# Two-stream modulated transformer trunk followed by a recurrent-head block

A Trainium2 kernel in Tile, and a series of changes to it. Each change is traced through the code, then its result is given.

The kernel keeps 256 context and 256 latent tokens as eight feature tiles of 128 partitions and runs them through modulated norms, mixers and gated feed-forward layers, then through a second block with recurrent heads. Projection weights arrive by DMA in "wr" tiles, ScalarE and VectorE (or GpSimd) split them into a high and a low half, and each of their products is three matmuls into PSUM. Modulation vectors are computed in between: `queue` holds matrix-vector pieces for TensorE, and `queue2` holds VectorE pieces followed by a `total`; both use the single "G" buffer of PSUM. `bg` and `bg2` pop entries up to counted targets, and `ahead` and the prefetch in `bg2` load weights early. Dependencies between reads and writes are tracked automatically, and each tag's slots are handed out in the order of first writes.

## The inputs

The reference program's inputs, by name, type and shape:

~~~text
x: float32 [1, 256, 1024]
c: float32 [1, 1024]
ctx: float32 [1, 256, 1024]
c_ctx: float32 [1024]
w_ada: float32 [2, 1024, 9216]
b_ada: float32 [2, 9216]
norm_w: float32 [2, 3, 1024]
w_ffn1_in: float32 [2, 1024, 5632]
w_ffn1_out: float32 [2, 2816, 1024]
w_ffn2_in: float32 [2, 1024, 5632]
w_ffn2_out: float32 [2, 2816, 1024]
w_in: float32 [2, 1024, 1952]
q_norm_w: float32 [2, 256]
kv_norm_w: float32 [2, 128]
w_uq: float32 [2, 256, 768]
w_ukv: float32 [2, 128, 1024]
conv_w: float32 [2, 3, 512]
w_out: float32 [2, 1024, 1024]
final_norm_w: float32 [1024]
c_2: float32 [1, 1024]
ctx_2: float32 [1, 256, 1024]
c_ctx_2: float32 [1024]
w_mod_2: float32 [1, 1024, 6144]
b_mod_2: float32 [1, 6144]
norm1_w_2: float32 [1, 1024]
w_in_2: float32 [1, 1024, 4624]
mlstm_gate_b_2: float32 [1, 16]
mlstm_conv_w_2: float32 [1, 3, 3, 1024]
mlstm_norm_w_2: float32 [1, 512]
hgrn_lb_logits_2: float32 [2, 2, 512]
hgrn_norm_w_2: float32 [1, 512]
w_out_2: float32 [1, 1024, 1024]
norm2_w_2: float32 [1, 1024]
w_up_2: float32 [1, 1024, 5632]
ffn_conv_w_2: float32 [1, 3, 3, 5632]
w_down_2: float32 [1, 2816, 1024]
final_norm_w_2: float32 [1024]
~~~

## The kernel

This version passes the check below. Parts that the changes do not touch are left out, as marked.

~~~python
import math
from collections import deque
from contextlib import ExitStack
import numpy as np
import concourse.bass as bass
import concourse.tile as tile
from concourse import mybir
F32 = mybir.dt.float32
F32R = mybir.dt.float32r
I32 = mybir.dt.int32
U8 = mybir.dt.uint8
AF = mybir.ActivationFunctionType
ALU = mybir.AluOpType
AX = mybir.AxisListType
PSUM = bass.MemoryType.PSUM
P = 128
T = 256
D = 1024
KD = 8
FF = 2816
NF = 22
HEADS = 8
EPS = 1e-6
ATTN_SCALE = 1.0 / math.sqrt(96.0)
HEAD_SCALE = 128.0 ** -0.5
CHUNKS = [(0, 6), (6, 12), (12, 18), (18, 22)]
CTX = slice(0, T)
LAT = slice(T, 2 * T)
ALL = slice(0, 2 * T)
BOTH = [(CTX, 0), (LAT, 1)]
ONLY_LAT = [(LAT, 1)]
ONLY_CTX = [(CTX, 0)]
BIG = 1e30
PE_VECS = [(0, 2), (0, 7), (0, 8), (1, 4), (2, 1), (2, 2), (2, 3), (2, 4), (2, 5)]
DVE_VECS = [(0, 3, 2), (0, 4, 2), (0, 5, 2), (0, 6, 2), (1, 0, 2), (1, 1, 2), (1, 2, 2), (1, 3, 2),
            (1, 5, 1), (1, 6, 1), (1, 7, 1), (1, 8, 1), (2, 0, 2)]
def _fm(v):
    return np.moveaxis(np.asarray(v).reshape(-1, P), 1, 0)
class _Pack:
    def __init__(self):
        self.cols, self.at, self.n = [], {}, 0
    def add(self, name, a):
        a = np.ascontiguousarray(a, np.float32)
        assert a.shape[0] == P
        self.at[name] = (self.n, a.shape[1])
        self.cols.append(a)
        self.n += a.shape[1]
    def array(self):
        return np.concatenate(self.cols, axis=1)
def _ktiles(w):
    K, M = w.shape
    return np.ascontiguousarray(w.reshape(K // P, P, M // P, P).transpose(2, 1, 0, 3))
def _moving(w):
    return np.ascontiguousarray(w.reshape(4, 2, P, 512).transpose(0, 2, 1, 3))
def _gemv(w):
    return w.reshape(8, P, 8, 4, 32).transpose(0, 1, 3, 2, 4)
def _gemv_rows(w, rows):
    w = w.reshape(8, P, 2, 4, 4, 32)
    return w.transpose(*((2, 0) if rows == 2 else (0, 2)), 1, 4, 3, 5).reshape(8, 2, P, 512)
def _rope_tables():
    t = np.arange(T)
    inv = (10000.0 ** (-np.arange(0, 16, 2, dtype=np.float64) / 16)).astype(np.float32)
    ar = (t // 64).astype(np.float32)[None, :] * inv[:, None]
    ac = (t % 64).astype(np.float32)[None, :] * inv[:, None]
    cos = np.concatenate([np.cos(ar), np.cos(ar), np.cos(ac), np.cos(ac)], axis=0)
    sin = np.concatenate([-np.sin(ar), np.sin(ar), -np.sin(ac), np.sin(ac)], axis=0)
    return cos.astype(np.float32), sin.astype(np.float32)
_SWAP = np.concatenate([np.arange(8, 16), np.arange(0, 8), np.arange(24, 32), np.arange(16, 24)])
def _layout(a):
    a = {k: np.asarray(v) for k, v in a.items()}
    out = {}
    out["xT"] = np.ascontiguousarray(
        np.concatenate([a["ctx"][0], a["x"][0]], axis=0).T.reshape(KD, P, 2 * T))
    out["c2T"] = np.ascontiguousarray(a["ctx_2"][0].T.reshape(KD, P, T))
    pk = _Pack()
    out["cc"] = np.concatenate([np.stack([_fm(a["c_ctx"]), _fm(a["c"][0])], axis=2).reshape(P, 16),
                                np.stack([_fm(a["c_ctx_2"]), _fm(a["c_2"][0])], axis=2).reshape(P, 16)], axis=1)
    pk.add("ident", np.eye(P, dtype=np.float32))
    pk.add("norm_w", _fm(a["norm_w"]))
# ... lines 80 to 93 left out
    pk.add("final2_w", _fm(a["final_norm_w_2"]))
    gb = a["mlstm_gate_b_2"][0].reshape(4, 4)
    pk.add("gate_b", np.concatenate([np.tile(gb[i], 8) for i in (0, 2, 1, 3)])[:, None])
    pk.add("mconv", _fm(a["mlstm_conv_w_2"]))
# ... lines 98 to 105 left out
    for i in range(2):
# ... lines 107 to 113 left out
        out[f"win{i}"] = _ktiles(w)
        u = a["w_uq"][i].reshape(256, 8, 96)
        u = np.concatenate([u, u[:, :, 64:][:, :, _SWAP]], axis=2).reshape(256, 1024)
        out[f"wuq{i}"] = np.ascontiguousarray(u.reshape(2, P, 2, 4, P).transpose(2, 1, 3, 0, 4))
        kv = a["w_ukv"][i].reshape(128, 8, 128)
        out[f"wukv{i}"] = np.ascontiguousarray(
            np.concatenate([kv[:, :, :64].reshape(128, 512), kv[:, :, 64:].reshape(128, 512)], axis=1))
        out[f"wo{i}"] = _ktiles(a["w_out"][i])
    w = a["w_ada"][0][:, :2 * D].reshape(4, 2, P, 2, 2, 4, 4, 32)
    out["wstart"] = np.ascontiguousarray(w.transpose(4, 3, 0, 2, 1, 6, 5, 7)).reshape(2, 2, 4, P, 2, 4, P)
    vec = lambda li, v: (a["w_ada"][li] if li < 2 else a["w_mod_2"][0])[:, v * D:v * D + D]
    out["wvp"] = np.stack([_gemv(vec(li, v)) for li, v in PE_VECS])
# ... lines 126 to 128 left out
    g = np.concatenate([np.tile(g[:, i], (1, 8)) for i in (0, 2, 1, 3)], axis=1)
# ... lines 130 to 138 left out
class Trunk:
    def __init__(self, ctx, tc, aps, at):
        self.tc, self.nc, self.a, self.at = tc, tc.nc, aps, at
        pool = lambda name, bufs, **k: ctx.enter_context(tc.tile_pool(name=name, bufs=bufs, **k))
# ... lines 143 to 153 left out
        self.cc = self.cp.tile([P, 32], F32, name="cc")
        nc.sync.dma_start(out=self.cc, in_=aps["cc"])
        self.ones = self.cp.tile([P, T], F32, name="ones")
        nc.vector.memset(self.ones, 1.0)
        self.pk = self.cp.tile([P, aps["pk"].shape[1]], F32, name="pk")
        self.msk = self.cp.tile([P, 7, P], U8, name="msk")
        self.queue, self.loaded, self.queue2, self.loaded2 = deque(), deque(), deque(), deque()
    def constants(self):
        nc = self.nc
        n = self.at["lb"][0]
        nc.sync.dma_start(out=self.pk[:, :n], in_=self.a["pk"][:, :n])
        self.ident = self.col("ident", 0, P)
        return lambda: nc.sync.dma_start(out=self.pk[:, n:], in_=self.a["pk"][:, n:])
    def col(self, name, i=0, n=1):
        o, _ = self.at[name]
        return self.pk[:, o + i:o + i + n]
    def ps(self, tag="B"):
        return self.pp.tile([P, 512], F32, tag=tag, name="ps", bufs={"A": 4, "B": 2, "O": 1}[tag])
    def next_ps(self):
        self.turn += 1
        return "OAB"[self.turn % 3]
    def slot(self, shape, dt=F32, name="a", tag="a"):
        return self.ap.tile([P] + list(shape), dt, tag=tag, name=name, **({"bufs": 4} if tag == "e" else {}))
    def pair(self, tag="a"):
        return self.slot([2, 512], F32R, "pr", tag)
    def tb(self, n=512, name="tb"):
        return self.tmp.tile([P, n], F32, tag="t", name=name)
    def ub(self, name="ub"):
        return self.tmp.tile([P, 512], F32, tag="u", name=name, bufs=2)
    def sm(self, n, name="sm"):
        return self.small.tile([P, n], F32, tag="s", name=name)
    def acc(self):
        return self.accp.tile([P, 512], F32, tag="acc", name="acc")
    def raw(self, src, shape, tag="wr"):
        t = (self.wr if tag == "wr" else self.ap).tile([P] + list(shape), F32, tag=tag, name="wr")
        self.nc.sync.dma_start(out=t, in_=src)
        return t
    def weight(self, src, a, b, pool=False):
        return self.split_w(self.raw(src, [a, b]), a, b, pool)
    def split_w(self, raw, a, b, pool=False, tag="ws"):
        nc = self.nc
        w = (self.ws if tag == "ws" else self.ap).tile([P, 2, a, b], F32R, tag=tag, name="ws")
        nc.scalar.copy(w[:, 0], raw)
        (nc.gpsimd if pool else nc.vector).tensor_tensor(out=w[:, 1], in0=raw, in1=w[:, 0], op=ALU.subtract)
        return w
    def split(self, src, pr, sl):
        self.nc.scalar.copy(pr[:, 0, sl], src)
        self.nc.vector.tensor_tensor(out=pr[:, 1, sl], in0=src, in1=pr[:, 0, sl], op=ALU.subtract)
    def mm3(self, ps, sh, sl, mh, ml, start, stop):
        mm = self.nc.tensor.matmul
        mm(ps, sh, mh, start=start, stop=False)
        mm(ps, sh, ml, start=False, stop=False)
        mm(ps, sl, mh, start=False, stop=stop)
    def proj(self, h, w, sl, tag="B", hsl=None):
        ps = self.ps(tag)
        n = len(h)
        hsl = hsl or sl
        for k in range(n):
            self.mm3(ps[:, sl], w[:, 0, k, :], w[:, 1, k, :], h[k][:, 0, hsl], h[k][:, 1, hsl], k == 0, k == n - 1)
        return ps
    def proj_n(self, h, ws, sls, tags):
        pss = [self.ps(t) for t in tags]
        n = len(h)
        for sl in sls:
            for k0, k1 in ((0, n - 5), (n - 5, n)):
                order = [(k, i) for k in range(k0, k1) for i in range(len(ws))]
                for k, i in order if k0 == 0 else sorted(order, key=lambda o: o[1]):
                    w = ws[i]
                    self.mm3(pss[i][:, sl], w[:, 0, k, :], w[:, 1, k, :], h[k][:, 0, sl], h[k][:, 1, sl],
                             k == 0, k == n - 1)
        return pss
    def silu_c(self, name):
        nc = self.nc
        c32 = self.cp.tile([P, 2 * KD + 30], F32, name="c32_" + name)
        nc.vector.memset(c32, 0.0)
        o = 16 * (name == "c2")
        nc.scalar.activation(c32[:, :2 * KD], self.cc[:, o:o + 16], AF.Silu)
        return c32
    def modvec(self, c32, w, bias, out, then):
        nc = self.nc
        box = {}
        def load(k0, tag):
            return [self.raw(w[k].rearrange("p j f i -> p j (f i)"), [4, 256], tag) for k in (k0, k0 + 1)]
        def piece(k0, wts):
            if k0 == 0:
                box["ps"] = self.pp.tile([P, 256], F32, tag="G", name="pg", bufs=1)
            ps = box["ps"]
            for k, wt in zip((k0, k0 + 1), wts):
                for j in range(4):
                    nc.tensor.matmul(ps[32 * j:32 * j + 32], c32[:, 2 * k:2 * k + 32], wt[:, j, :],
                                     start=k == 0, stop=k == KD - 1)
            if k0 < KD - 2:
                return
            tr = self.tmp.tile([P, 256], F32, tag="g", name="gtr", bufs=1)
            nc.vector.transpose(out=tr, in_=ps)
            nc.vector.tensor_tensor(
                out=out, in0=tr.rearrange("p (f i) -> p f i", i=32)[:, :, 0:2],
                in1=bias().unsqueeze(2).to_broadcast([P, 8, 2]), op=ALU.add)
            then()
        for k in range(0, KD, 2):
            self.queue.append((lambda tag, k=k: load(k, tag), lambda wts, k=k: piece(k, wts)))
    def bg(self, n):
        while self.done < n and self.queue:
            self.done += 1
            load, piece = self.queue.popleft()
            piece(self.loaded.popleft() if self.loaded else load("wr"))
    def ahead(self, n):
        for load, _ in list(self.queue)[len(self.loaded):max(n - self.done, 0)]:
            self.loaded.append(load("a"))
    def modvec2(self, c32, w, rows, bias, out, then):
        nc = self.nc
        box = {}
        def load(i):
            ts = [self.ub("gw") for _ in range(2)]
            for j, t in enumerate(ts):
                nc.sync.dma_start(out=t, in_=w[i, j])
            return ts
        def piece(i, wts):
            i0 = i % 4 if rows == 2 else i
            if i0 == 0:
                box["acc"] = [self.acc() for _ in range(2)]
            for j, wt in enumerate(wts):
                for a, k, row in ([(0, 2 * i0 + j, 0), (1, 2 * i0 + j, 1)] if rows == 2 else [(j, i, 1)]):
                    acc, c = box["acc"][a], c32[:, 2 * k + row:2 * k + row + 1]
                    if k == 0:
                        nc.vector.tensor_scalar(out=acc, in0=wt, scalar1=c, scalar2=None, op0=ALU.mult)
                    else:
                        nc.vector.scalar_tensor_tensor(out=acc, in0=wt, scalar=c, in1=acc, op0=ALU.mult, op1=ALU.add)
        def total(half):
            ps = self.pp.tile([P, 256], F32, tag="G", name="pg", bufs=1)
            for a, acc in enumerate(box["acc"]):
                for j in range(4):
                    nc.tensor.matmul(ps[32 * j:32 * j + 32, a * P:a * P + P], self.ones[:, 0:32],
                                     acc[:, j * P:j * P + P], start=True, stop=True)
            tr = self.tmp.tile([P, 256], F32, tag="g", name="gtr", bufs=1)
            nc.vector.transpose(out=tr, in_=ps)
            tr = tr.rearrange("p (a f i) -> p f a i", a=2, i=32)
            b = bias()
            if rows == 2:
                o = slice(4 * half, 4 * half + 4)
                nc.vector.tensor_tensor(out=out[:, o], in0=tr[:, :, :, 0],
                                        in1=b[:, o].unsqueeze(2).to_broadcast([P, 4, 2]), op=ALU.add)
            else:
                for a in range(2):
                    o = slice(4 * a, 4 * a + 4)
                    nc.vector.tensor_tensor(out=out[:, o], in0=tr[:, :, a:a + 1, 0], in1=b[:, o].unsqueeze(2), op=ALU.add)
            if half or rows == 1:
                then()
        for i in range(8):
            self.queue2.append((lambda i=i: load(i), lambda wts, i=i: piece(i, wts)))
            if i == 7 or (i == 3 and rows == 2):
                self.queue2.append((None, lambda wts, i=i: total(i // 4 if rows == 2 else 0)))
    def bg2(self, n, last):
        first = True
        while self.done2 < n and self.queue2 and (first or self.queue2[0][0]):
            self.done2 += 1
            load, piece = self.queue2.popleft()
            first = False
            if load is None:
                piece(None)
                continue
            wts = self.loaded2.popleft() if self.loaded2 else load()
            piece(wts)
            for load, _ in list(self.queue2)[:min(2, last - self.done2)]:
                if load is not None:
                    self.loaded2.append(load())
                    break
    def modulations(self):
        nc = self.nc
        self.c32 = c32 = self.silu_c("c")
        cs = [c32, c32, self.silu_c("c2")]
        self.mod = [self.cp.tile([P, n, KD, 2], F32, name=f"mod{i}") for i, n in enumerate((9, 9, 6))]
        self.A = [self.cp.tile([P, n, KD, 2], F32, name=f"A{i}") for i, n in enumerate((3, 3, 2))]
        def vec(li, v, rs, add):
            out = self.mod[li][:, v, :, rs]
            def then():
                if v % 3 == 1:
                    w = (self.col("norm_w", 24 * li + 8 * (v // 3), 8) if li < 2 else
                         self.col("norm1_w" if v == 1 else "norm2_w", 0, 8))
                    self.gain(self.A[li][:, v // 3, :, rs], out, w)
                if li < 2 and v in (2, 8):
                    nc.vector.tensor_scalar(out=out, in0=out, scalar1=0.5, scalar2=None, op0=ALU.mult)
            add(lambda: self.col("b_ada", 72 * li + 8 * v, 8) if li < 2 else self.col("b_mod", 8 * v, 8), out, then)
        for i, (li, v) in enumerate(PE_VECS):
            vec(li, v, slice(0, 2), lambda *a, i=i, li=li: self.modvec(cs[li], self.a["wvp"][i], *a))
        for i, (li, v, rows) in enumerate(DVE_VECS):
            vec(li, v, slice(2 - rows, 2),
                lambda *a, i=i, li=li, rows=rows: self.modvec2(cs[li], self.a["wvd"][i], rows, *a))
    def gain(self, out, scale, w):
        self.nc.vector.scalar_tensor_tensor(out=out, in0=scale, scalar=1.0, in1=w.unsqueeze(2).to_broadcast(out.shape),
                                            op0=ALU.add, op1=ALU.mult)
    def sumsq(self, acc, src, sl, first, w=1.0, pool=False):
        nc = self.nc
        if first:
            nc.scalar.activation(acc[:, sl], src[:, sl], AF.Square, scale=w)
        else:
# ... lines 350 to 365 left out
    def rsmall(self, acc, n, sl):
# ... lines 367 to 370 left out
        for c in range(c0, c1):
            nc.tensor.matmul(ps[:, c - c0:c - c0 + 1], acc[:, c * P:c * P + P], self.ones[:, 0:1],
                             start=True, stop=True)
        ms = self.sm(nt, "ms")
        nc.vector.tensor_scalar(out=ms, in0=ps[:, :nt], scalar1=1.0 / n, scalar2=EPS, op0=ALU.mult, op1=ALU.add)
        return self.rsqrt_small(ms, nt)
    def spread(self, r, nt, sl):
        nc = self.nc
        dg = self.tb(512, "dg")
        nc.vector.tensor_tensor(out=dg[:, :nt * P].rearrange("p (c t) -> p c t", t=P),
                                in0=self.ident.unsqueeze(1).to_broadcast([P, nt, P]),
                                in1=r.unsqueeze(2).to_broadcast([P, nt, P]), op=ALU.mult)
        pr = self.ps("A")
        nc.tensor.matmul(pr[:, sl], self.ones[:, 0:P], dg[:, :nt * P], start=True, stop=True)
        return pr
    def rstat(self, acc, n, sl):
        return self.spread(self.rsmall(acc, n, sl), (sl.stop - sl.start) // P, sl)
    def modulate(self, h, x, r, A, sh, k, sl, s):
        nc = self.nc
        t = self.tb(512, "nt")
        nc.vector.scalar_tensor_tensor(out=t[:, sl], in0=x[k][:, sl], scalar=A[:, k, s:s + 1], in1=r[:, sl],
                                       op0=ALU.mult, op1=ALU.mult)
        nc.scalar.activation(h[k][:, 0, sl], t[:, sl], AF.Identity, bias=sh[:, k, s:s + 1])
        nc.vector.scalar_tensor_tensor(out=h[k][:, 1, sl], in0=t[:, sl], scalar=sh[:, k, s:s + 1],
                                       in1=h[k][:, 0, sl], op0=ALU.add, op1=ALU.subtract)
    def norms(self, x, A, sh, streams, each=None, bg=0, pre=None):
        acc = self.acc()
        if len(streams) > 1:
            self.ahead(bg)
        h, todo = [], []
        for i, (sl, s) in enumerate(streams):
            for m in range(KD):
                if each:
                    each(m, sl, s)
                self.sumsq(acc, x[m], sl, m == 0, pool=len(streams) > 1)
                if pre and i == len(streams) - 1 and m == 3:
                    self.pre = [self.weight(src, KD, P) for src in pre]
                    self.ahead(bg)
                if todo:
                    h.append(self.pair())
                    todo.pop(0)()
            r = self.rstat(acc, D, sl)
            todo = [lambda k=k, r=r, sl=sl, s=s: self.modulate(h, x, r, A, sh, k, sl, s) for k in range(KD)]
            if i == len(streams) - 1:
                self.bg(bg)
        for f in todo:
            if len(h) < KD:
                h.append(self.pair())
            f()
        return h
    def residual(self, ps, x, gate, m, streams):
        for sl, s in streams:
            self.nc.vector.scalar_tensor_tensor(out=x[m][:, sl], in0=ps[:, sl], scalar=gate[:, m, s:s + 1],
                                                in1=x[m][:, sl], op0=ALU.mult, op1=ALU.add)
    def down_group(self, src, k0, nk, m0, nm, pool=False):
        return self.split_w(self.raw_group(src, k0, nk, m0, nm), nm * nk, P, pool)
    def raw_group(self, src, k0, nk, m0, nm):
        raw = self.wr.tile([P, nm * nk, P], F32, tag="wr", name="wr")
        self.nc.sync.dma_start(out=raw.rearrange("p (m k) c -> p m k c", k=nk),
                               in_=src[m0:m0 + nm, :, k0:k0 + nk, :].rearrange("m p k c -> p m k c"))
        return raw
    def down(self, x, acts, w, j, m, sl, gate, streams, tag=None, hsl=None):
        ps = self.proj(acts, w[:, :, j:j + len(acts), :], sl, tag or self.next_ps(), hsl)
        self.residual(ps, x, gate, m, streams)
    def tail(self, x, acts, src, k0, gate, hsl=None, pool=False):
        nk = len(acts)
        nm = KD // nk
        ws = []
        for g in range(nk):
            if 2 * g < nk:
                w = self.down_group(src, k0, nk, nm * g, nm, pool)
                ws += [w[:, :, nk * i:nk * i + nk] for i in range(nm)]
            else:
                raw = self.raw_group(src, k0, nk, nm * g, nm)
                for i in range(0, nm, 4 // nk):
                    w = self.split_w(raw[:, nk * i:nk * i + 4], 4, P, pool, "a")
                    ws += [w[:, :, nk * j:nk * j + nk] for j in range(4 // nk)]
        return lambda m, sl, s: self.down(x, acts, ws[m], 0, m, sl, gate, [(sl, s)], hsl=hsl)
    def ffn(self, x, sl, ups, up, wo, gate, streams, bg=(0, 0), pool=0):
        pend, f, n0, d0 = [], 0, self.done, self.done2
        for c0, c1 in CHUNKS:
            acts = [self.pair("e" if i < 2 else "a") for i in range(c1 - c0)]
            while f < c1:
                n = ups(f)
                up(f, acts[f - c0:f - c0 + n])
                f += n
                while len(pend) >= max(c1 - f + 1, 1):
                    pend.pop(0)()
                self.bg(min(n0 + (bg[0] - n0) * f / CHUNKS[0][1], bg[0]))
                f0 = CHUNKS[0][1] if n0 < bg[0] else 0
                self.bg2(min(d0 + (bg[1] - d0) * max(f - f0, 0) / (NF - 2 - f0), bg[1]), bg[1])
            if c1 == NF:
                return self.tail(x, acts, wo, c0, gate, pool=pool)
            def one(m, c0=c0, c1=c1, acts=acts):
                w = self.weight(wo[m, :, c0:c1, :], c1 - c0, P, m < pool)
                self.down(x, acts, w, 0, m, sl, gate, streams)
            pend = [lambda m=m, one=one: one(m) for m in range(KD)]
    def swiglu(self, x, h, wi, wo, gate, streams, bg=(0, 0)):
        nc = self.nc
        sl = slice(streams[0][0].start, streams[-1][0].stop)
        def up(f, out):
            n = len(out)
            ws = self.pre if f == 0 else [self.weight(wi[f, u], KD, P) for u in range(2)]
            if f == 0 and self.begun:
                pss, self.begun = self.begun, None
                for ps, w in zip(pss, ws):
                    for k in range(4, KD):
                        self.mm3(ps, w[:, 0, k, :], w[:, 1, k, :], h[k][:, 0], h[k][:, 1], False, k == KD - 1)
            else:
                pss = self.proj_n(h, ws, [s[0] for s in streams] if f == 0 else [sl],
                                  ["A", "A", "B", "B"] if n == 2 else ["AAB"[f % 3]] * 2)
            for i, a in enumerate(out):
                sg = self.tb(512, "sg")
                nc.scalar.activation(sg[:, sl], pss[2 * i][:, sl], AF.Silu)
                nc.vector.tensor_tensor(out=sg[:, sl], in0=sg[:, sl], in1=pss[2 * i + 1][:, sl], op=ALU.mult)
                self.split(sg[:, sl], a, sl)
        return self.ffn(x, sl, lambda f: 2 if f == 0 else 1, up, wo, gate, streams, bg)
    def small_norm(self, src, n, nw, sl):
        nc = self.nc
        acc = self.acc()
        for i, s in enumerate(src):
            self.sumsq(acc, s, sl, i == 0)
        r = self.rstat(acc, n, sl)
        out = []
        for i, s in enumerate(src):
            t = self.tb(512, "nt")
            nc.vector.scalar_tensor_tensor(out=t[:, sl], in0=s[:, sl], scalar=nw[:, i:i + 1], in1=r[:, sl],
# ... lines 498 to 509 left out
    def mixer(self, li, x, h, gate, full):
# ... lines 511 to 514 left out
        W = lambda j: self.weight(win[j], KD, P)
# ... lines 516 to 549 left out
        def step(n=1):
            for _ in range(n):
                next(fill, None)
# ... lines 553 to 603 left out
        def weights(pr, tq):
            n = (2 if tq < 2 else 4) * P
            pes = []
            for hd in (2 * pr, 2 * pr + 1):
                S = self.ps("A")
# ... lines 609 to 661 left out
    def start(self):
# ... lines 663 to 665 left out
        for m in range(KD):
            t = self.xp.tile([P, 512], F32, tag="x", name="x")
# ... lines 668 to 673 left out
    def first_vector(self, half, v, tag):
# ... lines 675 to 677 left out
        ps = self.pp.tile([P, 256], F32, tag="G", name="pg", bufs=1) if tag == "G" else self.ps(tag)
# ... lines 679 to 684 left out
        tr = self.tmp.tile([P, 256], F32, tag="g", name="gtr", bufs=1)
# ... lines 686 to 692 left out
    def first_norm(self, x):
# ... lines 694 to 701 left out
        h = [self.pair() for _ in range(KD)]
        def half(k0):
            for k in range(k0, k0 + 4):
                for sl, s in BOTH:
                    self.modulate(h, x, r, self.A[0][:, 0], self.mod[0][:, 0], k, sl, s)
# ... lines 707 to 741 left out
    def lower_bound(self):
        nc = self.nc
        l0, l1 = self.col("lb", 0, 8), self.col("lb", 8, 8)
        c1 = self.cp.tile([P, 8], F32, name="c1")
# ... lines 746 to 753 left out
        nc.vector.tensor_tensor(out=c1, in0=e1, in1=mx, op=ALU.mult)
        nc.vector.tensor_scalar(out=c1, in0=c1, scalar1=1.0 - 2.0 ** -23, scalar2=0.5, op0=ALU.min, op1=ALU.mult)
        self.c1 = c1
    def dwconv(self, y, ps, name, stride, j, lat, ctx=None):
        nc = self.nc
        w = lambda dy, dx: self.col(name, (3 * (dy + 1) + dx + 1) * stride + j)
        sl = slice(ctx.start if ctx else lat.start, lat.stop)
        nc.scalar.activation(y[:, sl], ps[:, sl], AF.Identity, scale=w(0, 0))
        v = lambda t: t[:, lat].rearrange("p (r c) -> p r c", c=64)
        cut = lambda d, n: (slice(max(0, -d), n - max(0, d)), slice(max(0, d), n - max(0, -d)))
        for dy in (0, -1, 1):
            for dx in (0, -1, 1):
                if dy == 0 and dx == 0:
                    continue
                (ro, ri), (co, ci) = cut(dy, 4), cut(dx, 64)
                nc.vector.scalar_tensor_tensor(out=v(y)[:, ro, co], in0=v(ps)[:, ri, ci], scalar=w(dy, dx),
                                               in1=v(y)[:, ro, co], op0=ALU.mult, op1=ALU.add)
                if ctx and dy == 0:
                    co, ci = cut(dx, T)
                    nc.vector.scalar_tensor_tensor(out=y[:, ctx][:, co], in0=ps[:, ctx][:, ci], scalar=w(dy, dx),
                                                   in1=y[:, ctx][:, co], op0=ALU.mult, op1=ALU.add)
    def head_stat(self, ss, ht, hd):
        for q in range(2):
            sq = self.tb(P, "sq")
            self.nc.scalar.activation(sq, ht[:, q * P:q * P + P], AF.Square,
                                      accum_out=ss[:, 2 * hd + q:2 * hd + q + 1])
    def head_out(self, ss, ht, gates, nw, out):
# ... lines 781 to 786 left out
        for hd in range(4):
            pt = self.ps("A")
            for q in range(2):
                dg = self.tb(P, "dg")
                nc.vector.tensor_scalar(out=dg, in0=self.ident, scalar1=r[:, 2 * hd + q:2 * hd + q + 1],
                                        scalar2=None, op0=ALU.mult)
                nc.tensor.matmul(pt[:, q * P:q * P + P], ht[hd][:, q * P:q * P + P], dg, start=True, stop=True)
            g = self.tb(T, "hg")
            gates(g, pt[:, :T], hd)
            nc.scalar.activation(out[hd][:, 0], g, AF.Copy, scale=nwh[:, hd:hd + 1])
            nc.vector.scalar_tensor_tensor(out=out[hd][:, 1], in0=g, scalar=nwh[:, hd:hd + 1],
                                           in1=out[hd][:, 0], op0=ALU.mult, op1=ALU.subtract)
    def block2(self, x, each, rc):
        nc = self.nc
        tt, stt, ts = nc.vector.tensor_tensor, nc.vector.scalar_tensor_tensor, nc.vector.tensor_scalar
        mm, act = nc.tensor.matmul, nc.scalar.activation
        self.lower_bound()
        mod, A = self.mod[2], self.A[2]
        raw = self.raw(self.a["msk"], [7, P])
        nc.vector.tensor_copy(self.msk, raw)
        self.ahead(28)
        h = [self.pair() for _ in range(KD)]
        pc = self.spread(rc, 2, CTX)
        W = lambda j: self.weight(self.a["w2"][j], KD, P)
        acc, acc2 = self.acc(), self.acc()
        fw = self.col("final_w", 0, 8)
        for m in range(KD):
            each(m, LAT, 1)
            self.sumsq(acc, x[m], LAT, m == 0)
            self.sumsq(acc2, x[m], LAT, m == 0, fw[:, m:m + 1], pool=True)
            self.modulate(h, x, pc, A[:, 0], mod[:, 0], m, CTX, 0)
            if m == 3:
                ws = [W(j) for j in (0, 5, 6, 7)]
        self.bg(28)
        fA = self.cp.tile([P, KD, 2], F32, name="fA")
        tt(out=fA, in0=A[:, 0], in1=fw.unsqueeze(2).to_broadcast([P, KD, 2]), op=ALU.mult)
        ps = self.ps("A")
        for i, a_ in enumerate((acc, acc2)):
            for c in range(2):
                mm(ps[:, 2 * i + c:2 * i + c + 1], a_[:, T + c * P:T + c * P + P], self.ones[:, 0:1],
                   start=True, stop=True)
        ms = self.sm(4, "ms")
        ts(out=ms, in0=ps[:, 0:4], scalar1=1.0 / D, scalar2=None, op0=ALU.mult)
        ts(out=ms[:, 0:2], in0=ms[:, 0:2], scalar1=EPS, scalar2=None, op0=ALU.add)
        stt(out=ms[:, 2:4], in0=ms[:, 0:2], scalar=EPS, in1=ms[:, 2:4], op0=ALU.mult, op1=ALU.add)
        rr = self.rsqrt_small(ms, 4)
        dg = self.tb(512, "dg")
        tt(out=dg.rearrange("p (c t) -> p c t", t=P), in0=self.ident.unsqueeze(1).to_broadcast([P, 4, P]),
           in1=rr.unsqueeze(2).to_broadcast([P, 4, P]), op=ALU.mult)
        pr = self.ps("A")
        mm(pr, self.ones[:, 0:P], dg, start=True, stop=True)
        for k in range(KD):
            t = self.tb(512, "nt")
            stt(out=t[:, LAT], in0=x[k][:, LAT], scalar=fA[:, k, 1:2], in1=pr[:, LAT], op0=ALU.mult, op1=ALU.mult)
            act(h[k][:, 0, LAT], t[:, LAT], AF.Identity, bias=mod[:, 0, k, 1:2])
            stt(out=h[k][:, 1, LAT], in0=t[:, LAT], scalar=mod[:, 0, k, 1:2], in1=h[k][:, 0, LAT],
                op0=ALU.add, op1=ALU.subtract)
        for k in range(KD):
            stt(out=x[k][:, LAT], in0=x[k][:, LAT], scalar=fw[:, k:k + 1], in1=pr[:, CTX], op0=ALU.mult, op1=ALU.mult)
        b2 = Block2(self, x)
        first = self.proj_n(h, ws, [CTX, LAT], "AABB")
        b2.gates(first[0])
        for i in range(8):
            b2.z(first[i + 1] if i < 3 else self.proj(h, W(5 + i), ALL), i // 4, i % 4)
        for d in range(2):
            b2.decays(d)
# ... lines 853 to 857 left out
        W = lambda j, pool=False: self.weight(self.a["w2"][j], KD, P, pool)
        def values(which):
            pv = []
            def part(q):
                if q == 0:
                    pv.extend(self.ps(t) for t in "ABBO")
                w = self.weight(self.a["w2v"][which, q], 2, 512, True)
                for kk in range(2):
                    hk = h[2 * q + kk]
                    for j in range(4):
                        jj = slice(j * P, j * P + P)
                        self.mm3(pv[j], hk[:, 0, jj], hk[:, 1, jj], w[:, 0, kk], w[:, 1, kk],
                                 q == 0 and kk == 0, q == 3 and kk == 1)
                if q == 3:
                    b2.v(which, pv)
            return [lambda q=q: part(q) for q in range(4)]
        mk = [lambda hd=hd: b2.mk_(self.proj(h, W(13 + hd, True), ALL, "A"), hd) for hd in range(4)]
        mq = [lambda hd=hd: b2.mq_(self.proj(h, W(17 + hd), LAT, "A"), hd) for hd in range(4)]
        mo = [lambda hd=hd: b2.mo_(self.proj(h, W(21 + hd), LAT, "A"), hd) for hd in range(4)]
        hg = [lambda hd=hd: b2.hg_(self.proj(h, W(25 + hd), LAT, "A"), hd) for hd in range(4)]
        lv = [lambda i=i: b2.level(i) for i in range(9)]
        v0, v1 = values(0), values(1)
        order = [v0[0], lv[0], mk[0], v0[1], lv[1], mk[1], v0[2], lv[2], mk[2], v0[3], lv[3], mk[3],
                 v1[0], lv[4], mq[0], lv[5], v1[1], lv[6], mq[1], v1[2], lv[7], mq[2], lv[8], v1[3], mq[3]]
        for f in order:
            f()
        hl = slice(0, T)
        wo2 = self.a["wo2"]
        def out_h(g):
            w = self.down_group(wo2, 4, 4, 2 * g, 2)
            for i in range(2):
                self.down(x, b2.mix[4:], w, 4 * i, 2 * g + i, LAT, mod[:, 2], ONLY_LAT, "A", hl)
        b2.mlstm1(0)
        for hd in range(4):
            b2.hout(hd)
            hg[hd]()
        b2.mlstm1(1)
        mo[0]()
        b2.mlstm2(0)
        mo[1]()
        b2.finish_h()
        b2.mlstm1(2)
        mo[2]()
        b2.mlstm2(1)
        mo[3]()
        b2.mlstm1(3)
        out_h(0)
        b2.mlstm2(2)
        out_h(1)
        b2.mlstm2(3)
        out_h(2)
        out_h(3)
        self.bg(32)
        b2.finish_m()
        wup = self.a["wup"]
        h = self.norms(x, A[:, 1], mod[:, 3], ONLY_LAT, self.tail(x, b2.mix[:4], wo2, 0, mod[:, 2], hl),
                       36, pre=[wup[f, u] for f in range(2) for u in range(2)])
        def up(f, out):
            n = len(out)
            ws = self.pre if f == 0 else [self.weight(wup[f, u], KD, P, True) for u in range(2)]
            if n == 2:
                pss = self.proj_n(h, ws, [LAT], "AABB")
            else:
                pss = [self.proj(h, w, LAT, "AAB"[f % 3]) for w in ws]
            for i, a in enumerate(out):
                ys = []
                for gu in range(2):
                    y = self.tb(512, "y")
                    self.dwconv(y, pss[2 * i + gu], "fconv", 44, 22 * gu + f + i, LAT)
                    ys.append(y[:, LAT])
                act(ys[0], ys[0], AF.Silu)
                tt(out=ys[0], in0=ys[0], in1=ys[1], op=ALU.mult)
                self.split(ys[0], a, LAT)
# ... lines 931 to 941 left out
def _flat(t):
    return t.rearrange("p a b -> p (a b)")
class Block2:
    def __init__(self, t, x):
        self.t, self.nc, self.c1 = t, t.nc, t.c1
        self.mh, self.hh = [u[:, CTX] for u in x[:4]], [u[:, CTX] for u in x[4:]]
        self.ssm, self.ssh = (t.cp.tile([P, 8], F32, name=n) for n in ("ssm", "ssh"))
# ... lines 949 to 953 left out
    def gates(self, pg):
# ... lines 955 to 958 left out
        H, F, B = slice(0, 64), slice(0, 32), slice(32, 64)
        gi, gf = t.slot([2, 512], name="gi"), t.slot([2, 512], name="gf")
        ig, bs, lf, l2 = gi[:, 0], gi[:, 1], gf[:, 0], gf[:, 1]
        act(ig[H], pg[0:64], AF.Identity, bias=gb[0:64])
        act(lf[H], pg[64:128], AF.Identity, bias=gb[64:128])
        act(l2[H], lf[H], AF.Abs)
        act(l2[H], l2[H], AF.Tanh, scale=0.5)
        act(l2[H], l2[H], AF.Ln, scale=0.5, bias=0.5)
        stt(out=lf[H], in0=lf[H], scalar=0.0, in1=l2[H], op0=ALU.min, op1=ALU.add)
        rv = lambda u, sl: u[B, sl][:, ::-1]
        a, mx = ig, l2
# ... lines 970 to 994 left out
    def twice_silu(self, out, src):
        th = self.t.tb(512, "th")[:, :src.shape[-1]]
        self.nc.scalar.activation(th, src, AF.Tanh, scale=0.5)
        self.nc.vector.scalar_tensor_tensor(out=out, in0=th, scalar=1.0, in1=src, op0=ALU.add, op1=ALU.mult)
    def hq_(self, ps, hd):
        self.twice_silu(self.hq[:, hd], ps[:, LAT])
# ... lines 1001 to 1126 left out
    def mq_(self, ps, hd):
        t = self.t
        if hd % 2 == 0:
            u = t.ub("mq")
            self.mq += [u[:, CTX], u[:, LAT]]
        y = t.tb(512, "y")
        t.dwconv(y, ps, "mconv", 8, hd, LAT)
        self.twice_silu(self.mq[hd], y[:, LAT])
    def mo_(self, ps, hd):
        if hd == 0:
            self.mo = self.t.slot([4, T], name="mo")
        self.nc.scalar.activation(self.mo[:, hd], ps[:, LAT], AF.Tanh, scale=0.5)
    def hg_(self, ps, hd):
        if hd == 0:
            self.hg = self.t.slot([4, T], name="hg")
        self.twice_silu(self.hg[:, hd], ps[:, LAT])
    def mlstm1(self, hd):
        t, nc = self.t, self.nc
        stt = nc.vector.scalar_tensor_tensor
        mm, act = nc.tensor.matmul, nc.scalar.activation
        tri, cols = t.col("tri", 0, T), self.cols
        S = [t.ps("A"), t.ps("A")]
        for s in range(4):
            mm(S[s // 2][:, (s % 2) * T:(s % 2) * T + T], self.mk[hd][:, s * P:s * P + P], self.mq[hd],
               start=True, stop=True)
        pm = t.ps("O")
        self.w = getattr(self, "w", [])
        for d in range(2):
            row = 32 * d + hd
            mb = pm[:, d * T:d * T + T]
            mm(mb, t.ident[0:64, row:row + 1].to_broadcast([64, P]), self.mx[0:64], start=True, stop=True)
            w = t.slot([4, T], name="w", tag="e")
            ac = lambda s: cols[:, 64 * s + row:64 * s + row + 1]
            for s in range(2):
                act(w[:, s], mb, AF.Exp, scale=-1.0, bias=ac(s))
            for s in range(2):
                dg = slice(s * P, s * P + P)
                u = t.tb(P, "tr")
                stt(out=u, in0=mb[:, dg], scalar=ac(2 + s), in1=tri[:, d * P:d * P + P],
                    op0=ALU.subtract, op1=ALU.add)
                act(w[:, 2 + s, dg], u, AF.Exp, scale=-1.0)
            fs, ft = (0, slice(P, T)) if d == 0 else (1, slice(0, P))
            act(w[:, 2 + fs, ft], mb[:, ft], AF.Exp, scale=-1.0, bias=ac(2 + fs))
            sc = 0.25 * HEAD_SCALE
            stt(out=w[:, 0:2], in0=S[0].rearrange("p (a b) -> p a b", b=T), scalar=sc, in1=w[:, 0:2],
                op0=ALU.mult, op1=ALU.mult)
            for s in range(2):
                cs = slice(0, T) if s == fs else slice(s * P, s * P + P)
                stt(out=w[:, 2 + s, cs], in0=S[1][:, s * T:s * T + T][:, cs], scalar=sc, in1=w[:, 2 + s, cs],
                    op0=ALU.mult, op1=ALU.mult)
            self.w.append(w)
    def mlstm2(self, hd):
        t, nc = self.t, self.nc
        tt, stt, ts = nc.vector.tensor_tensor, nc.vector.scalar_tensor_tensor, nc.vector.tensor_scalar
        mm, cols, mv, ht = nc.tensor.matmul, self.cols, self.mv, self.mh[hd]
        nums = []
        for d in range(2):
            w, fs = self.w.pop(0), d
            pn = t.ps("B")
            for q in range(2):
                ss = [0, 1, 2 + q] + ([2 + fs] if q != fs else [])
                for i, s in enumerate(ss):
                    mm(pn[:, q * 130:q * 130 + 130], w[:, s, q * P:q * P + P], mv[s][:, hd, :],
                       start=i == 0, stop=i == len(ss) - 1)
            nums.append(pn)
        for q in range(2):
            for d in range(2):
                row = 32 * d + hd
                pn = nums[d]
                den = t.sm(2, "den")
                nc.vector.tensor_copy(den[:, 0:1], pn[:, q * 130 + P:q * 130 + P + 1])
                stt(out=den[:, 1:2], in0=den[:, 0:1], scalar=-1.0, in1=den[:, 0:1], op0=ALU.mult, op1=ALU.max)
                tt(out=den[:, 1:2], in0=den[:, 1:2], in1=cols[:, 256 + 64 * q + row:257 + 64 * q + row], op=ALU.max)
                nc.vector.reciprocal(den[:, 0:1], den[:, 1:2])
                if d == 0:
                    ts(out=ht[:, q * P:q * P + P], in0=pn[:, q * 130:q * 130 + P], scalar1=den[:, 0:1], scalar2=None,
                       op0=ALU.mult)
                else:
                    stt(out=ht[:, q * P:q * P + P], in0=pn[:, q * 130:q * 130 + P], scalar=den[:, 0:1], in1=ht[:, q * P:q * P + P],
                        op0=ALU.mult, op1=ALU.add)
        t.head_stat(self.ssm, ht, hd)
# ... lines 1208 to 1216 left out
    def finish_m(self):
        t, nc = self.t, self.nc
        t.head_out(self.ssm, self.mh, lambda g, pt, hd: nc.vector.scalar_tensor_tensor(
            out=g, in0=self.mo[:, hd], scalar=1.0, in1=pt, op0=ALU.add, op1=ALU.mult),
            t.col("mnorm", 0, 4), self.mix[:4])
def build(tc, aps, at):
    with ExitStack() as ctx:
        t = Trunk(ctx, tc, aps, at)
        t.block2(*t.layers())
def kernel(**inputs):
# ... lines 1227 to 1231 left out
    for name, v in arrays.items():
        ins[f"in_{name}"] = v
        aps[name] = nc.dram_tensor(f"in_{name}", v.shape, mybir.dt.from_np(v.dtype), kind="ExternalInput").ap()
    aps["out"] = nc.dram_tensor("out_0", (KD, P, T), F32, kind="ExternalOutput").ap()
# ... lines 1236 to 1241 left out
~~~

## The check

Each version is built for the chip and then run in the instruction-level simulator with its race detector on. The run must end, and the outputs must be finite and agree with the reference within bounds. A version can fail by a data race (a PSUM bank conflict among them), a semaphore race, a deadlock, NaN or inf, wrong values, a read of memory that it has not written, or a refusal by the build. The simulator fills memory that was never written with NaN and refuses most reads of bytes that still belong to an earlier tile. Tile gives a tile its slot at its first write; tiles of one tag take their slots in the order in which the code first writes them, while other ready work may be reordered; a deadlock over slots is found when the kernel is built.

## Change 1, to the kernel above

~~~diff
--- before.py
+++ after.py
@@ -304,11 +304,9 @@
             if i == 7 or (i == 3 and rows == 2):
                 self.queue2.append((None, lambda wts, i=i: total(i // 4 if rows == 2 else 0)))
     def bg2(self, n, last):
-        first = True
-        while self.done2 < n and self.queue2 and (first or self.queue2[0][0]):
+        while self.done2 < n and self.queue2:
             self.done2 += 1
             load, piece = self.queue2.popleft()
-            first = False
             if load is None:
                 piece(None)
                 continue
~~~

The change drops the `first` condition from `bg2`, so one call keeps popping `queue2` until `done2` reaches `n`, and a `total` entry may follow a piece in the same call. Two things are to be checked: whether each piece takes from `loaded2` the tiles of its own load, and whether `total` gets the one `"G"` buffer and reads `box["acc"]` before the next vector replaces it.

With `rows == 2` a vector puts four pieces, a total, four pieces and a total into `queue2`; with `rows == 1` it puts eight pieces and one total. Two totals never stand side by side. After each piece the prefetch looks at `min(2, last - self.done2)` entries and loads the first that has a load, which is the next piece, directly or behind one total. A total takes the `continue` and neither loads nor pops `loaded2`. So `loaded2` holds at most one pair, two "u" tiles for `bufs=2`, and the next piece pops that pair.

`total` is emitted while `box["acc"]` still names the pair its pieces filled; piece `i == 4` rebinds it afterwards, and each vector has its own `box`. Its matmuls write "G" and the transpose emitted right behind reads it, so the next total waits on nothing later in the code. In `ffn`, pending `bg` entries set `f0` to 6: `bg` reaches `bg[0]` by `f == 6`, and `bg2` moves from `f == 7`. The printed `bg` targets 28, 32 and 36 count whole four-entry vectors; where those passed to `ffn`, in lines left out, do so too, no group is open then.

Verdict: it passes the check.

Result: the version passed the check.

## Change 2, on top of change 1

~~~diff
--- before.py
+++ after.py
@@ -55,8 +55,8 @@
 def _gemv(w):
     return w.reshape(8, P, 8, 4, 32).transpose(0, 1, 3, 2, 4)
 def _gemv_rows(w, rows):
-    w = w.reshape(8, P, 2, 4, 4, 32)
-    return w.transpose(*((2, 0) if rows == 2 else (0, 2)), 1, 4, 3, 5).reshape(8, 2, P, 512)
+    w = w.reshape(8, P, 2, 512)
+    return (w.transpose(2, 0, 1, 3) if rows == 2 else w.transpose(0, 2, 1, 3)).reshape(8, 2, P, 512)
 def _rope_tables():
     t = np.arange(T)
     inv = (10000.0 ** (-np.arange(0, 16, 2, dtype=np.float64) / 16)).astype(np.float32)
@@ -282,21 +282,14 @@
         def total(half):
             ps = self.pp.tile([P, 256], F32, tag="G", name="pg", bufs=1)
             for a, acc in enumerate(box["acc"]):
-                for j in range(4):
-                    nc.tensor.matmul(ps[32 * j:32 * j + 32, a * P:a * P + P], self.ones[:, 0:32],
-                                     acc[:, j * P:j * P + P], start=True, stop=True)
-            tr = self.tmp.tile([P, 256], F32, tag="g", name="gtr", bufs=1)
-            nc.vector.transpose(out=tr, in_=ps)
-            tr = tr.rearrange("p (a f i) -> p f a i", a=2, i=32)
-            b = bias()
-            if rows == 2:
-                o = slice(4 * half, 4 * half + 4)
-                nc.vector.tensor_tensor(out=out[:, o], in0=tr[:, :, :, 0],
-                                        in1=b[:, o].unsqueeze(2).to_broadcast([P, 4, 2]), op=ALU.add)
-            else:
-                for a in range(2):
-                    o = slice(4 * a, 4 * a + 4)
-                    nc.vector.tensor_tensor(out=out[:, o], in0=tr[:, :, a:a + 1, 0], in1=b[:, o].unsqueeze(2), op=ALU.add)
+                for f in range(4):
+                    c = 2 * f + a if rows == 2 else 4 * a + f
+                    nc.tensor.matmul(ps[:, c:c + 1], acc[:, f * P:f * P + P], self.ones[:, 0:1], start=True, stop=True)
+            o = out[:, 4 * half:4 * half + 4] if rows == 2 else out
+            n = 8 // rows
+            nc.vector.tensor_tensor(out=o, in0=ps[:, 0:8].rearrange("p (f r) -> p f r", r=rows),
+                                    in1=bias()[:, 4 * half:4 * half + n].unsqueeze(2).to_broadcast([P, n, rows]),
+                                    op=ALU.add)
             if half or rows == 1:
                 then()
         for i in range(8):
@@ -899,6 +892,7 @@
         b2.mlstm2(1)
         mo[3]()
         b2.mlstm1(3)
+        self.ahead(32)
         out_h(0)
         b2.mlstm2(2)
         out_h(1)
~~~

The change keeps the weight rows from `_gemv_rows` in natural column order, sums them in `total` by one-column matmuls without the transpose, and calls `self.ahead(32)` before `out_h(0)`. Two things are to be checked: whether column `c` of `ps` matches the feature and row written to `out`, and whether tag `"a"` has slots for the tiles in `loaded` until `self.bg(32)` consumes them.

With `reshape(8, P, 2, 512)` the 512 columns stay natural: column `f * P + m` is feature `m` of block `f` in its half. The matmul with `self.ones[:, 0:1]` sums over partitions and leaves that feature on partition `m` of column `c`. For two rows `c = 2 * f + a`, and `(f r)` with `r=2` reads block `f`, row `a`, into `out[:, 4 * half:4 * half + 4]`. For one row `4 * a + f` runs over blocks 0 to 7. The eight columns share a bank and each has `start=True`; the Trainium skill's page "PSUM — Partial Sum Buffer" says this clears written bits, not data, and no column is added to again.

`self.bg(28)` has brought `done` to 28, so `ahead(32)` loads four entries, eight "a" tiles. The eight pairs of `h` have their last readers in `hg` and `mo[3]`, above the new line, and free eight slots. `out_h` and `mlstm2` write no "a" tile. Each piece of `self.bg(32)` needs only its own two tiles, "G" and, at `k0 == 6`, "g", and `finish_m` writes `mix[:4]` behind them.

Verdict: it passes the check.

Result: the version passed the check.

## Change 3, to the kernel above

~~~diff
--- before.py
+++ after.py
@@ -901,17 +901,18 @@
         b2.mlstm2(1)
         mo[3]()
         b2.mlstm1(3)
+        self.ahead(92)
         out_h(0)
         b2.mlstm2(2)
         out_h(1)
         b2.mlstm2(3)
         out_h(2)
         out_h(3)
-        self.bg(32)
+        self.bg(92)
         b2.finish_m()
         wup = self.a["wup"]
         h = self.norms(x, A[:, 1], mod[:, 3], ONLY_LAT, self.tail(x, b2.mix[:4], wo2, 0, mod[:, 2], hl),
-                       36, pre=[wup[f, u] for f in range(2) for u in range(2)])
+                       96, pre=[wup[f, u] for f in range(2) for u in range(2)])
         def up(f, out):
             n = len(out)
             ws = self.pre if f == 0 else [self.weight(wup[f, u], KD, P, True) for u in range(2)]
~~~

The change adds `self.ahead(92)` before `out_h(0)` and raises the later `self.bg` target from 32 to 92 and the `norms` target from 36 to 96. Two things are to be checked: whether tag `"a"` has slots for every tile that `ahead` loads before `self.bg(92)` consumes them, and whether the vectors left in `queue` are complete before `norms` and `ffn` read `mod` and `A`.

`queue` gets nine `PE_VECS` vectors of four entries, 36 in all, and `self.bg(28)` has brought `done` to 28. The slice in `ahead(92)` ends with the queue: eight entries, 16 tiles of tag "a". The eight pairs of `h` have their last readers in `hg` and `mo[3]`, emitted above, so eight slots come free without later code. `out_h` and `mlstm2` write no "a" tile. A piece needs only its own two tiles, "G" and, at `k0 == 6`, "g", and its eight matmuls free both tiles, so loads 9 to 16 wait at most for pieces 1 to 4. `mix[:4]`, written in `finish_m`, comes later in the tag: it waits for the loads, and they do not wait for it.

`self.bg(92)` pops while `queue` has entries, so it runs all eight and `done` stops at 36. Those are (2, 4), whose `then` writes `A[:, 1]`, and (2, 5); (2, 3) was entries 25 to 28. All stand in the code before `norms` reads `A[:, 1]` and `mod[:, 3]`. In `norms`, `ahead` slices an empty list and `bg(96)` returns at once, so nothing is left for `ffn`.

Verdict: it passes the check.

Result: the version passed the check.

## Change 4, to the kernel above

~~~diff
--- before.py
+++ after.py
@@ -804,7 +804,8 @@
         mod, A = self.mod[2], self.A[2]
         raw = self.raw(self.a["msk"], [7, P])
         nc.vector.tensor_copy(self.msk, raw)
-        self.ahead(28)
+        self.bg(80)
+        self.ahead(84)
         h = [self.pair() for _ in range(KD)]
         pc = self.spread(rc, 2, CTX)
         W = lambda j: self.weight(self.a["w2"][j], KD, P)
@@ -817,7 +818,7 @@
             self.modulate(h, x, pc, A[:, 0], mod[:, 0], m, CTX, 0)
             if m == 3:
                 ws = [W(j) for j in (0, 5, 6, 7)]
-        self.bg(28)
+        self.bg(84)
         fA = self.cp.tile([P, KD, 2], F32, name="fA")
         tt(out=fA, in0=A[:, 0], in1=fw.unsqueeze(2).to_broadcast([P, KD, 2]), op=ALU.mult)
         ps = self.ps("A")
@@ -879,7 +880,8 @@
         v0, v1 = values(0), values(1)
         order = [v0[0], lv[0], mk[0], v0[1], lv[1], mk[1], v0[2], lv[2], mk[2], v0[3], lv[3], mk[3],
                  v1[0], lv[4], mq[0], lv[5], v1[1], lv[6], mq[1], v1[2], lv[7], mq[2], lv[8], v1[3], mq[3]]
-        for f in order:
+        for i, f in enumerate(order):
+            self.bg(84 + i // 3)
             f()
         hl = slice(0, T)
         wo2 = self.a["wo2"]
~~~

The change calls `self.bg(80)` early in `block2`, raises the next `ahead` and `bg` targets from 28 to 84, and calls `self.bg` before each step of `order`. Two things are to be checked: whether the pieces run by `self.bg(80)` find free `"wr"` and `"G"` slots there, and whether every vector in `queue` is complete before its reader, whichever call drains it.

`bg` loops `while self.done < n and self.queue`, and `queue` gets 9 × 4 = 36 entries in all, so the target 80 drains it and `done` ends at 36. An entry without preloaded tiles calls `load("wr")` for two tiles, and `piece` emits at once the eight matmuls that read them; each pair is freed by work already emitted. The `msk` tile in front is read by the `tensor_copy` just above. "G" is written from `k0 == 0` and read by the transpose emitted at `k0 == 6`. The queue ends on a fourth entry, so every group closes inside this call.

Afterwards `queue` is empty, and so is `loaded`, which only ever holds tiles of the head entries. `self.ahead(84)` slices an empty list; `self.bg(84)`, the calls in `order` with targets up to 84 + 24 // 3 = 92, and the later targets 32 and 36 return at once. Every vector up to (2, 5), with its `then`, is written above the first read of `mod` and `A` in `block2`. Each owns its slice `self.mod[li][:, v, :, rs]`, so writing early overwrites nothing.

Verdict: it passes the check.

Result: the version passed the check.

## Change 5, on top of change 2

~~~diff
--- before.py
+++ after.py
@@ -55,8 +55,8 @@
 def _gemv(w):
     return w.reshape(8, P, 8, 4, 32).transpose(0, 1, 3, 2, 4)
 def _gemv_rows(w, rows):
-    w = w.reshape(8, P, 2, 512)
-    return (w.transpose(2, 0, 1, 3) if rows == 2 else w.transpose(0, 2, 1, 3)).reshape(8, 2, P, 512)
+    w = w.reshape(8, P, 2, 4, 4, 32)
+    return w.transpose(*((2, 0) if rows == 2 else (0, 2)), 1, 4, 3, 5).reshape(8, 2, P, 512)
 def _rope_tables():
     t = np.arange(T)
     inv = (10000.0 ** (-np.arange(0, 16, 2, dtype=np.float64) / 16)).astype(np.float32)
@@ -297,9 +297,11 @@
             if i == 7 or (i == 3 and rows == 2):
                 self.queue2.append((None, lambda wts, i=i: total(i // 4 if rows == 2 else 0)))
     def bg2(self, n, last):
-        while self.done2 < n and self.queue2:
+        first = True
+        while self.done2 < n and self.queue2 and (first or self.queue2[0][0]):
             self.done2 += 1
             load, piece = self.queue2.popleft()
+            first = False
             if load is None:
                 piece(None)
                 continue
~~~

The change restores the earlier column order in `_gemv_rows` and the `first` condition in `bg2`, and leaves the one-column matmuls of `total` in place. Two things are to be checked: whether `acc[:, f * P:f * P + P]` holds the features that `total` writes to `out` for that `f`, and whether every `total` still runs before its vector is read.

The restored `reshape(8, P, 2, 4, 4, 32)` splits a feature of one half into block, 32-group `j` and `i`, and the transpose ending in `1, 4, 3, 5` puts the 32-group in front of the block. Column `128 * j + 32 * b + i` of an accumulator is therefore feature `128 * b + 32 * j + i`. `total` still slices `acc[:, f * P:f * P + P]` and treats it as block `f`, partition by partition.

For `f = 1`, partition 0, the sum comes from column 128, which holds feature 32, but it goes to the place of feature 128 and gets that feature's bias. Only partitions with `m // 32 == f` are right, 32 of 128 in each column. Both settings of `rows` use the same order, so all 13 vectors of `DVE_VECS` are permuted: shifts, scales and gates of two layers and the shift (2, 0).

The `first` condition only leaves a total at the head of `queue2`, and the next call, with `first` true, pops it first. Nothing stalls and every value is finite, but the modulations belong to the wrong features, so the output is far off.

Verdict: it gives wrong values.

Result: the version gave wrong values.

~~~text
output 0 (1, 256, 1024): relative error 1.392e+00 (under 2e-2 is asked for); farthest at (0, 64, 434): 9.55864143371582 for -4.557989120483398
~~~
